# Weight sums of the io projection by accumulating DMA, mask setup moved to GpSimd scratch, and extra issue-order edges

A Trainium2 kernel in Tile, reviewed for correctness before it was run.

## The reference

~~~python
import jax, jax.numpy as jnp
from jax import lax
import numpy as np
D_MODEL = 1024
BATCH = 1
SEQ = 2048
DEPTH = 1
CHUNK = 64
POOL_WIDTH = D_MODEL // 2
POOL_WINDOWS = (2, 4, 8, 16)
POOL_GROUPS = len(POOL_WINDOWS)
POOL_GROUP_DIM = POOL_WIDTH // POOL_GROUPS
HGRN_HEAD_DIM = 128
HGRN_HEADS = (D_MODEL // 2) // HGRN_HEAD_DIM
HGRN_WIDTH = HGRN_HEADS * HGRN_HEAD_DIM
N_BRANCHES = 2
IN_COLS = POOL_WIDTH + 4 * HGRN_WIDTH + N_BRANCHES * D_MODEL
D_FF = 128 * ((8 * D_MODEL // 3 + 127) // 128)
CONV_WIDTH = 3
EPS = 1e-6
kernel_name = "hybrid_pool_hgrn2_convglu_trunk"
def rmsnorm(x, g):
    xf = x.astype(jnp.float32)
    y = xf * lax.rsqrt(jnp.mean(xf * xf, axis=-1, keepdims=True) + EPS) * g.astype(jnp.float32)
    return y.astype(x.dtype)
def pool_mixer(u, pool_w, pool_scale):
    B, S, _ = u.shape
    ug = u.reshape(B, S, POOL_GROUPS, POOL_GROUP_DIM).astype(jnp.float32)
    cs = jnp.cumsum(ug, axis=1)
    t = jnp.arange(1, S + 1, dtype=jnp.float32)
    outs = []
    for g, w in enumerate(POOL_WINDOWS):
        c_pad = jnp.pad(cs[:, :, g], ((0, 0), (w, 0), (0, 0)))
        win_sum = c_pad[:, w:] - c_pad[:, :S]
        count = jnp.minimum(t, float(w))[None, :, None]
        outs.append(win_sum / count - ug[:, :, g])
    pooled = jnp.stack(outs, axis=2).astype(u.dtype)
    mixed = jnp.einsum('bsgc,gcd->bsgd', pooled, pool_w).reshape(B, S, POOL_WIDTH)
    return mixed * pool_scale
def hgrn2_mixer(zq, zf, zi, zo, lb, norm_g):
    B, S, _ = zq.shape
    n_chunks = S // CHUNK
    H, Dh = HGRN_HEADS, HGRN_HEAD_DIM
    def heads(a):
        return a.reshape(B, S, H, Dh).astype(jnp.float32)
    q = jax.nn.silu(heads(zq))
    lbh = lb.reshape(H, Dh).astype(jnp.float32)
    f = lbh + (1.0 - lbh) * jax.nn.sigmoid(heads(zf))
    log_f = jnp.log(f)
    k = 1.0 - f
    v = heads(zi)
    def to_chunks(a):
        return a.reshape(B, n_chunks, CHUNK, H, Dh).transpose(1, 0, 3, 2, 4)
    causal = jnp.tril(jnp.ones((CHUNK, CHUNK), dtype=bool))
    def step(state, xs):
        qc, kc, vc, gc = xs
        b = jnp.cumsum(gc, axis=2)
        diff = b[:, :, :, None, :] - b[:, :, None, :, :]
        decay = jnp.exp(jnp.where(causal[:, :, None], diff, -jnp.inf))
        attn = jnp.einsum('bhtk,bhtsk,bhsk->bhts', qc, decay, kc)
        o = (jnp.einsum('bhts,bhsv->bhtv', attn, vc)
             + jnp.einsum('bhtk,bhkv->bhtv', qc * jnp.exp(b), state))
        b_last = b[:, :, -1:, :]
        new_state = (jnp.exp(b_last[:, :, 0, :])[..., None] * state
                     + jnp.einsum('bhsk,bhsv->bhkv', kc * jnp.exp(b_last - b), vc))
        return new_state, o
    s0 = jnp.zeros((B, H, Dh, Dh), jnp.float32)
    _, o = lax.scan(step, s0, (to_chunks(q), to_chunks(k), to_chunks(v), to_chunks(log_f)))
    o = o.transpose(1, 0, 3, 2, 4).reshape(B, S, H, Dh)
    o = o * lax.rsqrt(jnp.mean(o * o, axis=-1, keepdims=True) + EPS) * norm_g.astype(jnp.float32)
    o = o * jax.nn.silu(heads(zo))
    return o.reshape(B, S, HGRN_WIDTH).astype(zq.dtype)
def conv_glu_ffn(x, w_up, conv_w, conv_b, w_down):
    S = x.shape[1]
    h = x @ w_up
    hp = jnp.pad(h, ((0, 0), (CONV_WIDTH - 1, 0), (0, 0)))
    hc = sum(conv_w[j] * hp[:, j:j + S] for j in range(CONV_WIDTH)) + conv_b
    val, gate = jnp.split(hc, 2, axis=-1)
    return (jax.nn.silu(gate) * val) @ w_down
def setup_inputs(seed: int = 0) -> dict:
    key = jax.random.key(seed)
    ks = jax.random.split(key, 20)
    f32 = jnp.float32
    nrm = lambda k, shape, scale: (jax.random.normal(k, shape, f32) * scale).astype(f32)
    L = DEPTH
    return {
        "x": nrm(ks[0], (BATCH, SEQ, D_MODEL), 1.0),
        "norm1_g": 1.0 + nrm(ks[1], (L, D_MODEL), 0.02),
        "w_in": nrm(ks[2], (L, D_MODEL, IN_COLS), D_MODEL ** -0.5),
        "b_gate": nrm(ks[3], (L, N_BRANCHES * D_MODEL), 0.01),
        "pool_w": nrm(ks[4], (L, POOL_GROUPS, POOL_GROUP_DIM, POOL_GROUP_DIM), POOL_GROUP_DIM ** -0.5),
        "pool_scale": 1.0 + nrm(ks[5], (L, POOL_WIDTH), 0.02),
        "lb_logits": nrm(ks[6], (L, HGRN_WIDTH), 1.0),
        "hgrn_norm_g": 1.0 + nrm(ks[7], (L, HGRN_HEAD_DIM), 0.02),
        "w_pa": nrm(ks[8], (L, POOL_WIDTH, D_MODEL), POOL_WIDTH ** -0.5),
        "w_pb": nrm(ks[9], (L, HGRN_WIDTH, D_MODEL), HGRN_WIDTH ** -0.5),
        "w_o": nrm(ks[10], (L, D_MODEL, D_MODEL), D_MODEL ** -0.5),
        "norm2_g": 1.0 + nrm(ks[11], (L, D_MODEL), 0.02),
        "w_up": nrm(ks[12], (L, D_MODEL, 2 * D_FF), D_MODEL ** -0.5),
        "conv_w": nrm(ks[13], (L, CONV_WIDTH, 2 * D_FF), CONV_WIDTH ** -0.5),
        "conv_b": nrm(ks[14], (L, 2 * D_FF), 0.01),
        "w_down": nrm(ks[15], (L, D_FF, D_MODEL), D_FF ** -0.5),
        "final_g": 1.0 + nrm(ks[16], (D_MODEL,), 0.02),
    }
def reference(x, norm1_g, w_in, b_gate, pool_w, pool_scale, lb_logits, hgrn_norm_g,
              w_pa, w_pb, w_o, norm2_g, w_up, conv_w, conv_b, w_down, final_g):
    B, S, _ = x.shape
    lb_soft = jax.nn.softmax(lb_logits.astype(jnp.float32), axis=0)
    lb_cum = jnp.cumsum(lb_soft, axis=0)
    lower_bounds = lb_cum - lb_cum[0:1]
    splits = np.cumsum([POOL_WIDTH, HGRN_WIDTH, HGRN_WIDTH, HGRN_WIDTH, HGRN_WIDTH]).tolist()
    for l in range(DEPTH):
        xn = rmsnorm(x, norm1_g[l])
        z = xn @ w_in[l]
        u_pool, zq, zf, zi, zo, zg = jnp.split(z, splits, axis=-1)
        gates = jax.nn.sigmoid(zg + b_gate[l]).reshape(B, S, N_BRANCHES, D_MODEL)
        ya = pool_mixer(u_pool, pool_w[l], pool_scale[l]) @ w_pa[l]
        yb = hgrn2_mixer(zq, zf, zi, zo, lower_bounds[l], hgrn_norm_g[l]) @ w_pb[l]
        merged = gates[:, :, 0] * ya + gates[:, :, 1] * yb
        x = x + merged @ w_o[l]
        x = x + conv_glu_ffn(rmsnorm(x, norm2_g[l]), w_up[l], conv_w[l], conv_b[l], w_down[l])
    return rmsnorm(x, final_g)
_drawn_inputs = setup_inputs
def setup_inputs(seed=0):
    import zlib
    import numpy as np
    out = dict(_drawn_inputs(seed))
    spreads = {}
    factors = {'norm1_g': 3.888,
     'b_gate': 25.754,
     'pool_scale': 21.117,
     'hgrn_norm_g': 25.895,
     'norm2_g': 15.143,
     'conv_b': 31.219,
     'final_g': 8.174}
    for name, (base, spread) in spreads.items():
        noise = np.random.default_rng([zlib.crc32(name.encode()), seed]).standard_normal(out[name].shape)
        drawn = base * np.exp(spread * noise) if base else spread * noise
        out[name] = __import__('jax').numpy.asarray(drawn.astype(out[name].dtype))
    for name, factor in factors.items():
        out[name] = (out[name] * factor).astype(out[name].dtype)
    return out
~~~

## The kernel before

This version passed the check below.

Parts that the change does not touch are left out, as marked.

~~~python
from contextlib import ExitStack
import numpy as np
import concourse.bacc as bacc
import concourse.bass as bass
import concourse.tile as tile
from concourse import mybir
from concourse._compat import with_exitstack
from concourse.bass_utils import run_bass_kernel_spmd
F32 = mybir.dt.float32
F32R = mybir.dt.float32r
U8 = mybir.dt.uint8
AF = mybir.ActivationFunctionType
ALU = mybir.AluOpType
AX = mybir.AxisListType
P = 128
SEQ = 2048
D = 1024
KD = D // P
HEADS = 4
WIDTH = 512
C_U, C_Q, C_F, C_G = 0, 512, 1024, 1536
WINDOWS = (2, 4, 8, 16)
D_FF = 2816
MF = D_FF // P
EPS = 1e-6
TB = 512
NT = TB // P
SB = 1024
R_FORM = ("P1", "P2", "P4")
R_OUT = ("P1", "P6", "P5", "P7", "P4", "P3", "P2")
R_OUT_BANK = {"P1": "A", "P6": "B", "P5": "A", "P7": "B", "P4": "B", "P3": "A", "P2": "A"}
R_OUT_NEW = ("P1", "P6", "P5", "P3", "P2")
R_OUT_ADD = {"P1": ((1, 0, -1), (1, 1, 1), (0, 0, 1), (0, 1, -1)), "P6": ((1, 1, 1),),
             "P5": ((0, 1, 1), (1, 1, -1)), "P7": ((0, 1, -1),), "P4": ((0, 0, 1),),
             "P3": ((1, 1, -1),), "P2": ((1, 0, -1),)}
R_DN = ("P1", "P6", "P2", "P7", "P5", "P4", "P3")
R_DN_BANK = {"P1": "A", "P6": "B", "P2": "A", "P7": "B", "P5": "A", "P4": "B", "P3": "A"}
R_DN_NEW = ("P1", "P6", "P5")
R_DN_ADD = {"P1": ((1, 1, 1), (0, 0, 1), (0, 1, -1)), "P6": ((1, 1, 1),), "P2": ((1, 0, -1),),
            "P7": ((0, 1, -1),), "P5": ((0, 1, 1),), "P4": ((0, 0, 1),), "P3": ((1, 1, -1),)}
OUT = R_OUT, R_OUT_BANK, R_OUT_NEW, R_OUT_ADD
DOWN = R_DN, R_DN_BANK, R_DN_NEW, R_DN_ADD
ORDER = ("P1", "P6", "P5", "P7", "P2", "P4", "P3")
IO_ORDER = ("P1", "P2", "P6", "P5", "P7", "P4", "P3")
FORM = {"P1": "B11", "P2": "B21", "P3": "B22", "P4": "T4", "P5": "T1", "P6": "T2", "P7": "T3"}
FIRST = ("P1", "P6", "P5")
BANK = {"P1": "X", "P2": "X", "P6": "Z", "P7": "Z", "P4": "Z", "P5": "V", "P3": "V"}
PROJ = (("fq", 0), ("g", 0), ("u", 0), ("fq", 1), ("g", 1), ("g", 2), ("fq", 2), ("g", 3),
        ("u", 1), ("g", 4), ("fq", 3), ("g", 5), ("g", 6), ("g", 7))
M_ORDER = (0, 4, 1, 5, 2, 6, 3, 7)
N_SLOTS = 77
N_RUN = 3
N_HEADS = 2
GO_AT = 3
LEAD = 5
X_AT = 1
WARM = 24, 5
GO_IO = (("P2", 1), ("P2", 0))
G_POOL = 4
O_AT, O_LAG = 4, 1
FIN_WAIT = 4
AHEAD = 3
N_RAW = 8
GROUP = 4
SUM_LAG = 7
N_OPS = 6
LOOKAHEAD = 4
MM_PER_TICK = 6
@with_exitstack
def tile_trunk(
    ctx: ExitStack,
    tc: tile.TileContext,
# ... lines 73 to 84 left out
):
    nc = tc.nc
    pe, act, dve, pool, sp = nc.tensor, nc.scalar, nc.vector, nc.gpsimd, nc.sync
    const = ctx.enter_context(tc.tile_pool(name="const", bufs=1))
    small = ctx.enter_context(tc.tile_pool(name="small", bufs=8))
    rawp = ctx.enter_context(tc.tile_pool(name="rawp", bufs=N_RAW))
    opsp = ctx.enter_context(tc.tile_pool(name="opsp", bufs=N_OPS))
    slots = ctx.enter_context(tc.tile_pool(name="slots", bufs=N_SLOTS))
    dram = ctx.enter_context(tc.tile_pool(name="dram", bufs=1, space=bass.MemoryType.DRAM))
    banks = ctx.enter_context(tc.tile_pool(name="banks", bufs=8, space=bass.MemoryType.PSUM))
    def slot(name, cols=TB, dt=F32):
        return slots.tile([P, cols], dt, tag="s", name=name, padded_shape=[P, 528])
    def bank(name, cols=512):
        return banks.tile([P, cols], F32, tag="b", name=name, padded_shape=[P, 512])
# ... lines 99 to 101 left out
    count = [0, None]
    class Task:
        def __init__(self, gen):
            self.gen = gen
            self.wait = 0
# ... lines 107 to 120 left out
    def join(task):
        while task.live:
            task.step()
    def mm(*args, **kw):
        count[1] = pe.matmul(*args, **kw)
        count[0] += 1
        if count[0] % MM_PER_TICK == 0:
            tick()
    class Raw:
        def __init__(self, src):
            self.src = src
            self.tile = None
            self.last = 0
    class Stream:
        def __init__(self):
            self.raws = []
            self.ops = []
            self.n_raw = 0
            self.tiles = []
            self.next = 0
            self.done = 0
            self.pins = {}
            self.stop = None
        def raw(self, src):
            r = Raw(src)
            self.raws.append(r)
            return r
        def op(self, key, fn, raws):
            for r in raws:
                r.last = len(self.ops)
            self.ops.append((key, fn, raws))
        def load(self):
            r = self.raws[self.n_raw]
            r.tile = rawp.tile([P, 512], F32, tag="raw", name=f"raw{self.n_raw}")
            src = r.src
            if callable(src):
                store_kept()
                src = src()
            sp.dma_start(r.tile, src)
            self.n_raw += 1
        def load_ahead(self):
            j = len(self.tiles)
            while self.n_raw < len(self.raws):
                if self.n_raw >= N_RAW and self.raws[self.n_raw - N_RAW].last >= j:
                    return
                src = self.raws[self.n_raw].src
                if callable(src) and src() is None:
                    return
                self.load()
        def convert(self):
            j = len(self.tiles)
            key, fn, raws = self.ops[j]
            while any(r.tile is None for r in raws):
                self.load()
            store_kept()
            v = fn(f"w{j}")
            t = opsp.tile([P, 2, 512], F32R, tag="ops", name=f"ops{j}")
            n = int(np.prod(v.shape[1:]))
            hi, lo = t[:, 0, :n], t[:, 1, :n]
            if len(v.shape) == 3:
                hi = hi.rearrange("p (a b) -> p a b", a=v.shape[1])
                lo = lo.rearrange("p (a b) -> p a b", a=v.shape[1])
            self.mark = act.copy(hi, v)
            low = self.low = dve.tensor_tensor(lo, v, f32(hi), ALU.subtract)
            if j in self.pins:
                for ins, other in zip((self.mark, low), self.pins[j]):
                    behind(ins, other)
            self.tiles.append((key, t))
            self.load_ahead()
        def advance(self, n):
            for _ in range(n):
# ... lines 192 to 194 left out
                self.convert()
        def get(self, key):
            j = self.next
            while len(self.tiles) <= j:
# ... lines 199 to 206 left out
    def behind(ins, other):
        tc.add_manual_dep(ins.ins, other.ins.name, mybir.DependencyInfo(
            mybir.DependencyClass.NoSync, mybir.DependencyReason.DATA), reason="behind")
    urgent = [None]
    def first(ins):
        urgent[0] = ins
    def second(ins):
        if urgent[0] is not None:
            behind(ins, urgent[0])
        return ins
    def in_turn(ins):
        tc.add_manual_dep(ins.ins, count[1].ins.name, mybir.DependencyInfo(
            mybir.DependencyClass.NoSync, mybir.DependencyReason.SCHED_ONLY), reason="in turn")
    stream = Stream()
    class Sums:
        def __init__(self, name, groups):
            self.name, self.groups = name, groups
            self.where = {}
# ... lines 225 to 229 left out
        def make(self, g):
            n = len(self.groups[g][0])
            for k in ("s1", "s2", "s3", "s4"):
                nm = f"{self.name}{g}{k}"
                self.t[g, k] = dram.tile([P, n, 512], F32, tag=nm, name=nm)
# ... lines 235 to 252 left out
    def grouped(src, mv, mg, names):
# ... lines 254 to 258 left out
        return names, [part(mv, 0), part(mv, 1), part(mg, 0), part(mg, 1)]
    kept, keeping = {}, []
    def keep(key, t):
        nm = "kw" + "".join(str(c) for c in np.ravel(key[1])) + f"{key[0]}{key[2]}"
        kept[key] = dram.tile([P, 512], F32, tag=nm, name=nm)
        keeping.append((kept[key], t))
    def store_kept():
        while keeping:
            sp.dma_start(*keeping.pop(0))
    def plan_one(key, src):
        r = stream.raw(src)
        stream.op(key, lambda nm, r=r: r.tile, [r])
    SUM_OF = {"P5": "s1", "P6": "s2", "P7": "s3", "P3": "s4"}
    def plan_io(b0):
        for p in IO_ORDER:
            for k in range(4):
                q = [w_io[k, :, c * 512 : (c + 1) * 512] for c in (0, 3, 1, 2)]
                one = {"P1": 0, "P2": 1, "P4": 3}
                if p in one:
                    plan_one("io", q[one[p]])
                    continue
                if b0:
                    plan_one("io", lambda k=k, p=p: kept["io", k, p])
                    continue
                if p == "P5":
                    plan_one("io", lambda k=k: kept.get(("io", k, "P5")))
                    continue
                raws = [stream.raw(q[i]) for i in {"P6": (2, 3, 0), "P7": (2, 0), "P3": (1,)}[p]]
                if p == "P3":
                    raws.append(stream.raw(lambda k=k: kept.get(("io", k, "P6"))))
                def fn(nm, k=k, p=p, raws=raws):
                    t = raws[0].tile
                    for i, r in enumerate(raws[1:]):
                        t2 = slot(f"{nm}s{i}")
                        dve.tensor_tensor(t2, t, r.tile, ALU.add)
                        t = t2
                        keep(("io", k, "P5" if p == "P6" and not i else p), t)
                    return t
                stream.op("io", fn, raws)
    def plan_unit(key, src, kind, i, order, b0):
        mv, mg = proj_tiles(kind, i)
        if b0:
            unit = sums_of_unit(src, mv, mg, lambda p: lambda: kept["in", (kind, i), SUM_OF[p]])
        else:
            unit = weights_of_unit(src[mv], src[mg], (kind, i))
        for p in order:
            fn, raws = unit[p]()
            stream.op(key, fn, raws)
    def plan_mixer(b0):
        plan_io(b0)
# ... lines 309 to 324 left out
    def sums_of_unit(src, mv, mg, made):
        q = quarters(src[mv], src[mg])
        one = {"P1": q[0], "P2": q[1], "P4": q[3]}
        def plan(p):
            r = stream.raw(one[p] if p in one else made(p))
            return (lambda nm: r.tile), [r]
        return {p: (lambda p=p: plan(p)) for p in ORDER}
    def weights_of_unit(src_v, src_g, unit):
        src = quarters(src_v, src_g)
        raws, tmp = {}, {}
        def raw(i):
            if i not in raws:
                raws[i] = stream.raw(src[i])
            return raws[i]
        def comb(nm, key, x0, x1):
            t = slot(f"{nm}{key}")
            pool.tensor_tensor(t, x0, x1, ALU.add)
            tmp[key] = t
            keep(("in", unit, key), t)
            return t
        def plan(p):
            if p == "P5":
                return (lambda nm: tmp["s1"]), []
            rs = [raw(i) for i in {"P1": (0,), "P2": (1,), "P4": (3,), "P6": (0, 2, 3),
                                   "P7": (0, 2), "P3": (1,)}[p]]
            def fn(nm):
                t = [r.tile for r in rs]
                if p == "P6":
                    comb(nm, "s1", t[1], t[2])
                    return comb(nm, "s2", tmp["s1"], t[0])
                if p == "P7":
                    return comb(nm, "s3", t[1], t[0])
                if p == "P3":
                    return comb(nm, "s4", tmp["s2"], t[0])
                return t[0]
            return fn, rs
        return {p: (lambda p=p: plan(p)) for p in ORDER}
    def up_order():
        heads = [(0, 1), (2, 3), (4, 5)][:N_HEADS]
        res = [(m, p) for p in ("P1", "P2") for ms in heads for m in ms]
        res += [(m, p) for ms in heads for p in ("P6", "P5", "P7", "P4", "P3") for m in ms]
        rest = [(7 * m + 2 * i, m, p) for m in range(2 * N_HEADS, MF)
                for i, p in enumerate(ORDER)]
# ... lines 368 to 377 left out
    R_Q = (1, 2, 0, 3)
    R_ONE = {"P3": 1, "P2": 2, "P1": 3}
# ... lines 380 to 387 left out
    R_SUM = {"P5": "s1", "P6": "s2", "P7": "s3", "P4": "s4"}
# ... lines 389 to 433 left out
    ident = const.tile([P, P], F32, tag="ident", name="ident")
    pool.memset(ident, 0.0)
    pool.affine_select(out=ident, in_=ident, compare_op=ALU.not_equal, fill=1.0, base=0,
                       pattern=[[-1, P]], channel_multiplier=1)
    offs = []
    at = 0
# ... lines 440 to 443 left out
    cols = const.tile([P, at], F32, tag="cols", name="cols")
# ... lines 445 to 451 left out
    negs = const.tile([P, 16], F32, tag="negs", name="negs")
    pool.tensor_scalar(negs, cols[:, :16], -1.0, None, ALU.mult)
    neghalf = const.tile([P, 4], F32, tag="neghalf", name="neghalf")
    pool.memset(neghalf, -0.5)
    lbt = const.tile([P, 4, 4], F32, tag="lbt", name="lbt")
    masks = {}
    inv = const.tile([P, 4, 16], F32, tag="inv", name="inv")
    uhist = const.tile([P, 4, 16], F32, tag="uhist", name="uhist")
    hist = const.tile([P, 2 * MF, 2], F32, tag="hist", name="hist")
    state = {}
    state_at = {(0, h) for h in range(HEADS)}
    for h in range(HEADS):
        for par in range(2):
            state[h, par] = const.tile([P, P], F32, tag=f"st{h}_{par}", name=f"st{h}_{par}")
    def setup_task():
        pool.memset(uhist, 0.0)
        pool.iota(inv[:, 3], pattern=[[1, 16]], base=1, channel_multiplier=0,
                  allow_small_or_imprecise_dtypes=True)
        for g, w in enumerate(WINDOWS):
            pool.tensor_scalar(inv[:, g], inv[:, 3], float(w), None, ALU.min)
        flat_inv = inv.rearrange("p a b -> p (a b)")
        dve.reciprocal(flat_inv, flat_inv)
        yield 1
        keys = [(h, h, 0, h) for h in (1, 2, 4, 16)]
        keys += [(8 * h + t, 2 * h, t * h, h) for h in (4, 16) for t in range(2)]
        for key, x, off, w in keys:
            nb = 64 // x
            mf = slot(f"mf{key}", 64)
            pool.memset(mf, 1.0)
            v = mf.rearrange("p (b h) -> p b h", h=x)
            pool.affine_select(out=v, in_=v, pattern=[[-2 * x, nb], [0, x]],
                               compare_op=ALU.is_ge, fill=0.0, base=-off, channel_multiplier=1)
            pool.affine_select(out=v, in_=v, pattern=[[2 * x, nb], [0, x]],
                               compare_op=ALU.is_ge, fill=0.0, base=off + w - 1,
                               channel_multiplier=-1)
            m8 = const.tile([P, 64], U8, tag=f"m{key}", name=f"m{key}")
            yield 2
            dve.tensor_copy(m8, mf)
            masks[key] = m8.rearrange("p (b h) -> p b h", h=x)
        for t in range(2):
            mf = slot(f"mfd{t}", 64)
            pool.memset(mf, 0.0)
            pool.affine_select(out=mf, in_=mf, compare_op=ALU.not_equal, fill=1.0, base=-t,
                               pattern=[[-2, 64]], channel_multiplier=1)
            m8 = const.tile([P, 64], U8, tag=f"md{t}", name=f"md{t}")
            yield 2
            dve.tensor_copy(m8, mf)
            masks[-1 - t] = m8.unsqueeze(1)
        pool.memset(hist, 0.0)
        for h in range(HEADS):
            pool.memset(state[h, 0], 0.0)
    setup = []
    last_split = [None]
    def split(src, name, on_pool=False):
        hi = slot(name + "h", TB, F32R)
        lo = slot(name + "l", TB, F32R)
        if on_pool:
            up = pool.tensor_scalar(hi, src, 1.0, 0.0, ALU.mult, ALU.add)
        else:
            up = act.copy(hi, src)
        low = dve.tensor_tensor(lo, src, f32(hi), ALU.subtract)
        last_split[0] = up, low
        return hi, lo
    def chain_t(ps, w_of, xs, start=True, stop=True):
        n = len(xs)
        for k in range(n):
# ... lines 518 to 521 left out
            mm(ps, wl, xh, start=False, stop=stop and k == n - 1)
    def n_step(ps, w, xk, j, first, last, mark=None, **kw):
        xh, xl = xk
        a, b = xh[:, j * P : (j + 1) * P], xl[:, j * P : (j + 1) * P]
        mm(ps, a, w[:, 0], start=first, stop=False, **kw)
        if mark is not None:
            behind(count[1], mark)
        mm(ps, a, w[:, 1], start=False, stop=False, **kw)
        mm(ps, b, w[:, 0], start=False, stop=last, **kw)
    def warm(n, other=None):
        ps = bank("warm", P)
        for _ in range(n):
            ins = pe.transpose(ps, ident, ident)
            if other is not None:
                behind(ins, other)
    def rstd_of(ssq, n, scale, name):
        r = small.tile([P, 4], F32, tag="rstd", name=name)
        pool.tensor_scalar(r[:, :n], ssq, scale, EPS, ALU.mult, ALU.add)
        pool.tensor_tensor(r[:, :n], r[:, :n], neghalf[:, :n], ALU.pow)
        return r
    def row_rstd(halves, junk, name):
        ss = small.tile([P, 4], F32, tag="ssq", name=name + "ss")
        for hf in range(2):
            act.activation(junk[hf], halves[hf], AF.Square, scale=1.0 / 32.0,
                           accum_out=ss[:, hf : hf + 1])
            if not hf:
                pool.tensor_scalar(ss[:, 2:3], ss[:, 0:1], EPS, None, ALU.add)
        r = small.tile([P, 4], F32, tag="rstd", name=name + "r")
        pool.tensor_tensor(r[:, 1:2], ss[:, 1:2], ss[:, 2:3], ALU.add)
        pool.tensor_tensor(r[:, :1], r[:, 1:2], neghalf[:, :1], ALU.pow)
        return r
    def norm_rows(src, name, xs, after, lag=1):
        for j in range(NT):
            while (src, j) not in ready:
                yield 1
            halves = [xt[src, j, c] for c in range(2)]
            t = [slot(f"{name}xs{j}_{hf}") for hf in range(2)]
            r = row_rstd(halves, t, f"{name}{j}")
            if lag:
# ... lines 561 to 568 left out
    def transposed(xs, k, name, gain, ps=None):
        if ps is None:
            ps = bank(f"{name}t{k}")
            for j in range(NT):
# ... lines 573 to 576 left out
    def spill_rows(b):
        def after(j):
            for hf in range(2):
                t = xt.pop((("m", b), j, hf))
                d = dram.tile([P, 512], F32, tag=f"dx{b}_{j}_{hf}", name=f"dx{b}_{j}_{hf}")
                sp.dma_start(d, t)
                x2d[b, j, hf] = d
        return after
    def forms_a_task(src, gain, forms, full, after=lambda j: None, early=False):
        name = f"{src[0]}{src[1]}_"
        xs = {}
# ... lines 588 to 594 left out
        if early:
            warm(WARM[0])
        yield from norm_rows(src, name, xs, rows)
        yield 6
        def scaled(k, key, ps):
            hi, lo = (slot(f"{name}f{k}{c}", TB, F32R) for c in "hl")
            up = act.activation(hi, ps, AF.Copy, scale=col(gain + k))
            low = dve.scalar_tensor_tensor(lo, ps, col(gain + k), f32(hi), ALU.mult,
                                           ALU.subtract)
            forms[key].append((hi, lo))
            return up, low
        for k in range(len(pts)):
            stream.pins[k + 2] = scaled(k, "B11", pts[k])
# ... lines 608 to 628 left out
    def forms_b_task(src, gain, forms, full, after, go, early):
        name = f"{src[0]}{src[1]}_"
        xs = {}
        while early and not forms["B21"]:
            yield 1
        yield from norm_rows(src, name, xs, after, int(early))
        while not go():
            yield 2
        t1, b12, b22 = [], [], []
        def turned(k):
            ps = bank(f"{name}t{k}")
            for j in range(NT):
                ins = transpose(ps, xs, j, k)
            forms.setdefault("turned", []).append(ins)
            return ps
        def minus(key, k, ps, x1, c=None, op=ALU.subtract):
            t = slot(f"{name}{key}{k}")
            c = gain + (k if c is None else c)
            dve.scalar_tensor_tensor(t, ps, col(c), x1, ALU.mult, op)
            return t
        t3 = []
        for k in range(4):
# ... lines 651 to 659 left out
            if src[0] == "m":
                t = slot(f"{name}t3{k}")
                pool.tensor_tensor(t, full["B11"][k], t2, ALU.subtract)
                t3.append(t)
            elif not early:
                t3.append(minus("t3", k, p12, b22[k], op=ALU.add))
            forms["T2"].append(split(t2, f"{name}T2{k}"))
# ... lines 667 to 671 left out
        for k in range(4):
            if early:
                t = slot(f"{name}t3{k}")
                dve.tensor_tensor(t, full["B11"][k], full["T2"][k], ALU.subtract)
                t3.append(t)
            forms["T3"].append(split(t3[k], f"{name}T3{k}"))
            if early:
                stream.pins[20] = last_split[0]
            yield 1
        for k in range(4):
            while len(full["B21"]) <= k:
                yield 4
            t4 = slot(f"{name}t4{k}")
            ins = dve.tensor_tensor(t4, full["B21"][k], full["T2"][k], ALU.subtract)
            while early and k and len(forms.get("u3", ())) < 4:
                yield 1
            if early and k > 1:
                behind(ins, forms["u3"][3])
            forms["T4"].append(split(t4, f"{name}T4{k}"))
            if early and k == 1:
                behind(last_split[0][1], forms["u3"][3])
            if early and k:
                stream.pins[20 + k] = last_split[0]
                while len(stream.tiles) <= 20 + k:
                    stream.convert()
                stream.stop = 21 + k if k < 3 else None
                forms["low"] = stream.low
            if src[0] == "x" and not early:
                forms["B22"].append(split(b22[k], f"{name}B22{k}"))
            yield 1
        while len(forms["B22"]) < 4:
            k = len(forms["B22"])
            while early and len(forms.get("gate", ())) < 4:
                yield 1
            forms["B22"].append(split(b22[k], f"{name}B22{k}"))
            if early:
                behind(last_split[0][1], forms["gate"][3])
            yield 1
    x2d = {}
    def forms_of(kind, b, gain, after=lambda b: lambda j: None, early=False, go=lambda: True):
        forms = {k: [] for k in ("B11", "B21", "B22", "T1", "T2", "T3", "T4", "task")}
        full = {k: [] for k in ("B11", "B21", "T2")}
        first = Task(forms_a_task((kind, b), gain, forms, full, after(b), early))
        forms["task"].append(first)
        late = Task(forms_b_task((kind, b + 1), gain, forms, full, after(b + 1), go, early))
        return forms, first, late
    def need(forms, key, late):
        task = forms["task"][0] if key in ("B11", "B21") else late
# ... lines 720 to 722 left out
    def pool_task(b, g, u, w_mix, md):
        add = pool if g % 2 == 0 else dve
        w = WINDOWS[g]
        pool.tensor_copy(u[:, 1:16], uhist[:, g, 1:16])
        pool.tensor_copy(uhist[:, g, 1:16], u[:, 513:528])
        s = u
        k = 1
# ... lines 730 to 738 left out
        p = slot(f"p{b}_{g}")
        dve.scalar_tensor_tensor(p, s[:, 16:528], 1.0 / w, u[:, 16:528], ALU.mult, ALU.subtract)
        if b == 0:
            dve.tensor_tensor(p[:, :16], s[:, 16:32], inv[:, g], ALU.mult)
            dve.tensor_tensor(p[:, :16], p[:, :16], u[:, 16:32], ALU.subtract)
        pl = split(p, f"pl{b}_{g}")
        yield 6
# ... lines 746 to 753 left out
    def spill(t, name):
        d = dram.tile([P, TB], F32, tag=name, name=name)
# ... lines 756 to 761 left out
    def hgrn_task(b, h, d, q, vd, zd, od):
# ... lines 763 to 922 left out
        so = small.tile([P, 4], F32, tag="so", name=f"so{b}_{h}")
# ... lines 924 to 941 left out
    def value(dst, a, ps):
        if a is None:
            act.copy(dst, ps)
            return
        t, how = a
        if how == "from":
            return dve.tensor_tensor(dst, ps, t, ALU.subtract)
        return dve.tensor_tensor(dst, t, ps, ALU.add if how == "add" else ALU.subtract)
    class Unit:
        def __init__(self, name, key, emit):
            self.name, self.key, self.emit = name, key, emit
            self.bank = {}
            self.t = {}
        def tmp(self, k):
            t = slot(f"{self.name}_{k}")
            self.t[k] = t
            return t
        def multiply(self, p, forms, late):
            xs = need(forms, FORM[p], late)
            w = stream.get(self.key)
            kb = BANK[p]
            if kb not in self.bank:
                self.bank[kb] = bank(f"{self.name}_{kb}")
            ps = self.bank[kb]
            before = count[1]
            for k in range(4):
                wh, wl = w[:, 0, k * P : (k + 1) * P], w[:, 1, k * P : (k + 1) * P]
                xh, xl = xs[k]
                mm(ps, wh, xh, start=p in FIRST and k == 0, stop=False, skip_group_check=True)
                if k == 0 and self.key == "up":
                    behind(count[1], before)
                mm(ps, wh, xl, start=False, stop=False, skip_group_check=True)
                mm(ps, wl, xh, start=False, stop=k == 3, skip_group_check=True)
            stream.used(1)
        def after(self, p):
            bk, t = self.bank, self.t
            if p == "P1":
                act.copy(self.tmp("e1"), bk["X"])
            elif p == "P6":
                first(dve.tensor_tensor(self.tmp("u2"), t["e1"], bk["Z"], ALU.subtract))
            elif p == "P2":
                self.emit(0, 0, None, bk["X"])
            elif p == "P7":
                first(dve.tensor_tensor(self.tmp("u3"), bk["Z"], t["e1"], ALU.subtract))
                self.emit(1, 1, (t["u3"], "add"), bk["V"])
            elif p == "P4":
                self.emit(1, 0, (t["e1"], "from"), bk["Z"])
            elif p == "P3":
                self.emit(0, 1, (t["u2"], "sub"), bk["V"])
    class Rows:
        def __init__(self, name, key, how, nk, form, acc, ahead=0):
            self.name, self.key, self.nk, self.form, self.acc = name, key, nk, form, acc
            self.order, self.bank_of, self.new, self.adds = how
            self.ahead = ahead
            self.steps = [(p, k) for p in self.order for k in range(nk)]
            self.made = 0
            self.a, self.raw, self.ps = {}, {}, {}
        def get(self, step):
            if step not in self.raw:
                self.raw[step] = self.form(*step)
            return self.raw[step]
        def make(self, upto):
            while self.made < min(upto, len(self.steps)):
                for step in self.steps[self.made : self.made + 1 + self.ahead]:
                    self.get(step)
                p, k = self.steps[self.made]
                self.a[p, k] = split(self.get((p, k)), f"{self.name}_{p}_{k}")
                self.made += 1
        def run(self, p, hold=0, each=lambda k: None, done=lambda j: None, apart=False):
            i, nk, b = self.order.index(p), self.nk, self.bank_of[p]
            new = p in self.new
# ... lines 1013 to 1015 left out
            def step(j, k, w, other=None):
                n_step(ps[j], w, self.a[p, k], j, new and k == 0, k == nk - 1, other,
                       skip_group_check=True)
                if k == nk - 1:
                    for hf, c, sg in self.adds[p]:
                        t = self.acc[hf, j, c]
                        dve.tensor_tensor(t, t, ps[j], ALU.add if sg > 0 else ALU.subtract)
                    done(j)
            for k in range(nk - hold):
                self.make(i * nk + k + LEAD)
                w = stream.get(self.key)
                for j in range(NT):
                    step(j, k, w)
                stream.used(1)
                each(k)
            if hold:
                self.make((i + 1) * nk + LEAD - 1)
                ws = [stream.get(self.key) for k in range(nk - hold, nk)]
                for j in range(NT):
                    for n, k in enumerate(range(nk - hold, nk)):
                        step(j, k, ws[n], count[1] if apart and j and not n else None)
                stream.used(hold)
    def add_forms(two, forms, k, name, store=lambda p, t: None, sums=True, pin=lambda i: None,
                  eng=pool):
        def comb(p, x0, x1, op):
            if (p, k) in forms or x0 is None or x1 is None:
                return
            t = slot(f"{name}_{p}_{k}")
# ... lines 1044 to 1050 left out
        if not sums:
            return
        comb("P7", two.get((1, 0)), two.get((0, 0)), ALU.subtract)
        comb("P5", two.get((0, 0)), two.get((0, 1)), ALU.subtract)
        comb("P6", forms.get(("P5", k)), two.get((1, 0)), ALU.subtract)
        comb("P3", forms.get(("P6", k)), two.get((1, 1)), ALU.add)
    def proj_io(b0, forms, late, vd, zd):
        bk = {}
        e1, u2, u3 = {}, {}, {}
        def temp(d, key, j):
            d[j] = slot(f"io{b0}_{key}_{j}")
            return d[j]
        def out_v(hf, j, a):
            t = slot(f"v{b0}_{hf}_{j}")
            ins = value(t, a, bk["Y" if hf == 0 else "V"][j])
            if not (b0 or hf):
                behind(ins, stream.low)
            sp.dma_start(vd[hf][:, j, :], t)
        def out_z(hf, j, a):
            t = slot(f"z{b0}_{hf}_{j}")
            ins = value(t, a, bk["Z" if hf == 0 else "V"][j])
            act.activation(t, t, AF.Silu)
            sp.dma_start(zd[hf][:, j, :], t)
            return ins
        def after(p, j):
            if p == "P1":
                act.copy(temp(e1, "e1", j), bk["X"][j])
            elif p == "P2":
                out_v(0, j, (e1[j], "add"))
            elif p == "P6":
                dve.tensor_tensor(temp(u2, "u2", j), e1[j], bk["Z"][j], ALU.subtract)
            elif p == "P7":
                ins = dve.tensor_tensor(temp(u3, "u3", j), bk["Z"][j], e1[j], ALU.subtract)
                forms.setdefault("u3", []).append(ins)
                if b0:
                    out_z(1, j, (u3[j], "add"))
            elif p == "P4":
                out_z(0, j, (e1[j], "from"))
            elif p == "P3":
                out_v(1, j, (u2[j], "sub"))
        for p in IO_ORDER:
            if p == "P7" and not b0:
                setup.append(Task(setup_task()))
            xs = need(forms, FORM[p], late)
            kb = "Y" if p == "P2" else BANK[p]
            if kb not in bk:
                bk[kb] = [bank(f"io{b0}_{kb}_{j}") for j in range(NT)]
            for k in range(4):
                if (p, k) == GO_IO[b0 > 0]:
                    go_io[0] = True
                mark = None
                if p == "P2" and not b0:
# ... lines 1103 to 1106 left out
                    while len(stream.tiles) < min(10 + k, 12):
                        stream.convert()
                if (p, k, b0) == ("P7", 0, 0):
                    stream.stop = 21
                if (p, k, b0) == ("P4", 1, 0):
                    forms["gate"] = [out_z(1, j, (u3[j], "add")) for j in range(NT)]
                    behind(forms["gate"][0], forms["low"])
                w = stream.get("io")
                if (p, k, b0) == ("P1", 0, 0):
                    xh, xl = xs[0]
                    for n in range(3):
                        for j in range(NT):
                            mm(bk[kb][j], (xl if n == 2 else xh)[:, j * P : (j + 1) * P],
                               w[:, n % 2], start=n == 0, stop=False, skip_group_check=True)
                    stream.used(1)
                    continue
                for j in range(NT):
                    n_step(bk[kb][j], w, xs[k], j, p in FIRST + ("P2",) and k == 0, k == 3,
                           mark if k > 1 or j > 1 else None, skip_group_check=True)
                    if k == 3:
                        after(p, j)
                stream.used(1)
    def mixer(b0, forms, late):
        vd = [dram.tile([P, NT, 512], F32, tag=f"vd{b0}_{hf}", name=f"vd{b0}_{hf}")
              for hf in range(2)]
        zd = [dram.tile([P, NT, 512], F32, tag=f"zd{b0}_{hf}", name=f"zd{b0}_{hf}")
# ... lines 1133 to 1135 left out
        if b0 == 0:
            join(setup[0])
            prep.append(Task(prepare()))
        queue = []
        taken = [0]
        def runner():
            while taken[0] < 2 * HEADS:
                if queue:
                    taken[0] += 1
                    yield from hgrn_task(*queue.pop(0))
                else:
                    yield 1
        runners = [Task(runner()) for _ in range(N_RUN)]
        fq = {}
        def emit_fq(h):
            def emit(s, hf, a, ps):
                t = slot(f"{'fq'[s]}{b0 + hf}_{h}")
                fq[h, s, hf] = t
                if s == 0:
                    if a is None:
                        act.activation(t, ps, AF.Sigmoid)
                    else:
# ... lines 1158 to 1309 left out
    def ffn(b0, forms, late):
# ... lines 1311 to 1322 left out
        def emit_up(m):
# ... lines 1324 to 1338 left out
            def glu(hf):
# ... lines 1340 to 1348 left out
                def store(p, t):
                    name = f"dg{b0}_{p}_{k}"
                    d = dram.tile([P, TB], F32, tag=name, name=name)
# ... lines 1352 to 1382 left out
        def square(hf, j, c, scale=1.0):
            if (hf, j) not in fss:
                fss[hf, j] = small.tile([P, 4], F32, tag="fss", name=f"fss{b0}_{hf}_{j}")
# ... lines 1386 to 1393 left out
        def final_last(hf, j):
# ... lines 1395 to 1401 left out
            r = small.tile([P, 4], F32, tag="rstd", name=f"f{b0}_{hf}_{j}r")
# ... lines 1403 to 1450 left out
        EARLY = {"P5": 1, "P7": 2, "P2": 4, "P4": 6, "P3": 7}
# ... lines 1452 to 1526 left out
def kernel(**inputs):
# ... lines 1528 to 1561 left out
    aps = [nc.dram_tensor(n, v.shape, F32, kind="ExternalInput").ap() for n, v in feed.items()]
    out = nc.dram_tensor("out_0", (SEQ, D), F32, kind="ExternalOutput").ap()
# ... lines 1564 to 1568 left out
~~~

## The change

The P7 and P3 weight combinations of the io projection are formed by loading one operand (for P7 a quarter, for P3 the kept P6) into a raw tile and letting a GpSimd DMA add the other, so VectorE loses eight additions and the stream loses eight raw tiles. The mask setup builds its fp32 masks in the still unused `hist` and `uhist` and converts them on GpSimd, behind the last row-norm root. Further NoSync edges keep late T4 work behind the first `u3` of the up projection, and the P4 outputs behind the newest operand split.

~~~diff
--- before.py
+++ after.py
@@ -59,8 +59,9 @@
 G_POOL = 4
 O_AT, O_LAG = 4, 1
 FIN_WAIT = 4
 AHEAD = 3
+ADD_LAG = 3
 N_RAW = 8
 GROUP = 4
 SUM_LAG = 7
 N_OPS = 6
@@ -126,12 +127,17 @@
         count[0] += 1
         if count[0] % MM_PER_TICK == 0:
             tick()
     class Raw:
-        def __init__(self, src):
+        def __init__(self, src, plus=None):
             self.src = src
+            self.plus = plus
             self.tile = None
             self.last = 0
+        def add(self):
+            if self.plus is not None:
+                pool.dma_start(self.tile, self.plus, accum_op=ALU.add)
+                self.plus = None
     class Stream:
         def __init__(self):
             self.raws = []
             self.ops = []
@@ -140,10 +146,10 @@
             self.next = 0
             self.done = 0
             self.pins = {}
             self.stop = None
-        def raw(self, src):
-            r = Raw(src)
+        def raw(self, src, plus=None):
+            r = Raw(src, plus)
             self.raws.append(r)
             return r
         def op(self, key, fn, raws):
             for r in raws:
@@ -156,9 +162,14 @@
             if callable(src):
                 store_kept()
                 src = src()
             sp.dma_start(r.tile, src)
+            if r.plus is not None:
+                Task(self.add_later(r))
             self.n_raw += 1
+        def add_later(self, r):
+            yield ADD_LAG
+            r.add()
         def load_ahead(self):
             j = len(self.tiles)
             while self.n_raw < len(self.raws):
                 if self.n_raw >= N_RAW and self.raws[self.n_raw - N_RAW].last >= j:
@@ -171,8 +182,10 @@
             j = len(self.tiles)
             key, fn, raws = self.ops[j]
             while any(r.tile is None for r in raws):
                 self.load()
+            for r in raws:
+                r.add()
             store_kept()
             v = fn(f"w{j}")
             t = opsp.tile([P, 2, 512], F32R, tag="ops", name=f"ops{j}")
             n = int(np.prod(v.shape[1:]))
@@ -282,18 +295,24 @@
                     continue
                 if p == "P5":
                     plan_one("io", lambda k=k: kept.get(("io", k, "P5")))
                     continue
-                raws = [stream.raw(q[i]) for i in {"P6": (2, 3, 0), "P7": (2, 0), "P3": (1,)}[p]]
-                if p == "P3":
-                    raws.append(stream.raw(lambda k=k: kept.get(("io", k, "P6"))))
+                if p == "P6":
+                    raws = [stream.raw(q[i]) for i in (2, 3, 0)]
+                elif p == "P7":
+                    raws = [stream.raw(q[2], q[0])]
+                else:
+                    raws = [stream.raw(lambda k=k: kept.get(("io", k, "P6")), q[1])]
                 def fn(nm, k=k, p=p, raws=raws):
+                    if p != "P6":
+                        keep(("io", k, p), raws[0].tile)
+                        return raws[0].tile
                     t = raws[0].tile
                     for i, r in enumerate(raws[1:]):
                         t2 = slot(f"{nm}s{i}")
                         dve.tensor_tensor(t2, t, r.tile, ALU.add)
                         t = t2
-                        keep(("io", k, "P5" if p == "P6" and not i else p), t)
+                        keep(("io", k, "P6" if i else "P5"), t)
                     return t
                 stream.op("io", fn, raws)
     def plan_unit(key, src, kind, i, order, b0):
         mv, mg = proj_tiles(kind, i)
@@ -463,11 +482,15 @@
     for h in range(HEADS):
         for par in range(2):
             state[h, par] = const.tile([P, P], F32, tag=f"st{h}_{par}", name=f"st{h}_{par}")
     def setup_task():
-        pool.memset(uhist, 0.0)
-        pool.iota(inv[:, 3], pattern=[[1, 16]], base=1, channel_multiplier=0,
+        scratch = [hist.rearrange("p a b -> p (a b)")[:, :64], uhist.rearrange("p a b -> p (a b)")]
+        def mask_of():
+            scratch.reverse()
+            return scratch[0]
+        ins = pool.iota(inv[:, 3], pattern=[[1, 16]], base=1, channel_multiplier=0,
                   allow_small_or_imprecise_dtypes=True)
+        behind(ins, last_root[0])
         for g, w in enumerate(WINDOWS):
             pool.tensor_scalar(inv[:, g], inv[:, 3], float(w), None, ALU.min)
         flat_inv = inv.rearrange("p a b -> p (a b)")
         dve.reciprocal(flat_inv, flat_inv)
@@ -475,30 +498,31 @@
         keys = [(h, h, 0, h) for h in (1, 2, 4, 16)]
         keys += [(8 * h + t, 2 * h, t * h, h) for h in (4, 16) for t in range(2)]
         for key, x, off, w in keys:
             nb = 64 // x
-            mf = slot(f"mf{key}", 64)
-            pool.memset(mf, 1.0)
+            mf = mask_of()
+            behind(pool.memset(mf, 1.0), ins)
             v = mf.rearrange("p (b h) -> p b h", h=x)
             pool.affine_select(out=v, in_=v, pattern=[[-2 * x, nb], [0, x]],
                                compare_op=ALU.is_ge, fill=0.0, base=-off, channel_multiplier=1)
             pool.affine_select(out=v, in_=v, pattern=[[2 * x, nb], [0, x]],
                                compare_op=ALU.is_ge, fill=0.0, base=off + w - 1,
                                channel_multiplier=-1)
             m8 = const.tile([P, 64], U8, tag=f"m{key}", name=f"m{key}")
             yield 2
-            dve.tensor_copy(m8, mf)
+            pool.tensor_copy(m8, mf)
             masks[key] = m8.rearrange("p (b h) -> p b h", h=x)
         for t in range(2):
-            mf = slot(f"mfd{t}", 64)
-            pool.memset(mf, 0.0)
+            mf = mask_of()
+            behind(pool.memset(mf, 0.0), ins)
             pool.affine_select(out=mf, in_=mf, compare_op=ALU.not_equal, fill=1.0, base=-t,
                                pattern=[[-2, 64]], channel_multiplier=1)
             m8 = const.tile([P, 64], U8, tag=f"md{t}", name=f"md{t}")
             yield 2
-            dve.tensor_copy(m8, mf)
+            pool.tensor_copy(m8, mf)
             masks[-1 - t] = m8.unsqueeze(1)
         pool.memset(hist, 0.0)
+        pool.memset(uhist, 0.0)
         for h in range(HEADS):
             pool.memset(state[h, 0], 0.0)
     setup = []
     last_split = [None]
@@ -533,8 +557,9 @@
         for _ in range(n):
             ins = pe.transpose(ps, ident, ident)
             if other is not None:
                 behind(ins, other)
+    last_root = [None]
     def rstd_of(ssq, n, scale, name):
         r = small.tile([P, 4], F32, tag="rstd", name=name)
         pool.tensor_scalar(r[:, :n], ssq, scale, EPS, ALU.mult, ALU.add)
         pool.tensor_tensor(r[:, :n], r[:, :n], neghalf[:, :n], ALU.pow)
@@ -547,9 +572,9 @@
             if not hf:
                 pool.tensor_scalar(ss[:, 2:3], ss[:, 0:1], EPS, None, ALU.add)
         r = small.tile([P, 4], F32, tag="rstd", name=name + "r")
         pool.tensor_tensor(r[:, 1:2], ss[:, 1:2], ss[:, 2:3], ALU.add)
-        pool.tensor_tensor(r[:, :1], r[:, 1:2], neghalf[:, :1], ALU.pow)
+        last_root[0] = pool.tensor_tensor(r[:, :1], r[:, 1:2], neghalf[:, :1], ALU.pow)
         return r
     def norm_rows(src, name, xs, after, lag=1):
         for j in range(NT):
             while (src, j) not in ready:
@@ -681,9 +706,13 @@
         for k in range(4):
             while len(full["B21"]) <= k:
                 yield 4
             t4 = slot(f"{name}t4{k}")
+            while src[0] == "m" and k > 1 and not forms.get("u3"):
+                yield 1
             ins = dve.tensor_tensor(t4, full["B21"][k], full["T2"][k], ALU.subtract)
+            if src[0] == "m" and k > 1:
+                behind(ins, forms["u3"][0])
             while early and k and len(forms.get("u3", ())) < 4:
                 yield 1
             if early and k > 1:
                 behind(ins, forms["u3"][3])
@@ -957,8 +986,9 @@
             self.t[k] = t
             return t
         def multiply(self, p, forms, late):
             xs = need(forms, FORM[p], late)
+            self.forms = forms
             w = stream.get(self.key)
             kb = BANK[p]
             if kb not in self.bank:
                 self.bank[kb] = bank(f"{self.name}_{kb}")
@@ -981,9 +1011,11 @@
                 first(dve.tensor_tensor(self.tmp("u2"), t["e1"], bk["Z"], ALU.subtract))
             elif p == "P2":
                 self.emit(0, 0, None, bk["X"])
             elif p == "P7":
-                first(dve.tensor_tensor(self.tmp("u3"), bk["Z"], t["e1"], ALU.subtract))
+                ins = dve.tensor_tensor(self.tmp("u3"), bk["Z"], t["e1"], ALU.subtract)
+                first(ins)
+                self.forms.setdefault("u3", []).append(ins)
                 self.emit(1, 1, (t["u3"], "add"), bk["V"])
             elif p == "P4":
                 self.emit(1, 0, (t["e1"], "from"), bk["Z"])
             elif p == "P3":
@@ -1084,9 +1116,11 @@
                 forms.setdefault("u3", []).append(ins)
                 if b0:
                     out_z(1, j, (u3[j], "add"))
             elif p == "P4":
-                out_z(0, j, (e1[j], "from"))
+                ins = out_z(0, j, (e1[j], "from"))
+                if not b0:
+                    behind(ins, stream.low)
             elif p == "P3":
                 out_v(1, j, (u2[j], "sub"))
         for p in IO_ORDER:
             if p == "P7" and not b0:
~~~

## The check

The check is the build for the chip, then a run in the instruction-level simulator with its race detector on. The run must end, and the outputs must be finite and agree with the reference within bounds. The ways it can end:

A. it passes
B. a data race: two accesses to the same memory (SBUF, PSUM or DRAM) that nothing orders, a PSUM bank conflict among them
C. a semaphore race: a wait that different increments can meet, or an increment or clear that is not ordered with a wait and can change what the wait sees
D. deadlock or hang: instructions wait on each other for ever, whether the build finds the cycle, the simulator stops, or the run times out
E. NaN or inf turns up in an output or on the way
F. wrong values: finite, but they differ from the reference by more than the check allows
G. a read of memory that was never written or still holds another tile's data, or an access out of bounds
H. the build refuses the kernel: no space, an operand or instruction that the hardware rules do not allow, or a check of the builder such as low-precision accumulation
I. the chip stops the program with an error

## The review, before the run

**Accumulating DMA (least trusted).** `load()` issues `sp.dma_start(r.tile, src)`. Later `pool.dma_start(self.tile, self.plus, accum_op=ALU.add)` writes the same tile, so Tile sees a write after a write and waits for the load's full completion. The DMA page of the Trainium skill allows accumulation only from GpSimd, and both sides are fp32 `[128, 512]`, so there is no cast.

`add()` clears `plus`, so it runs exactly once. `convert()` calls `r.add()` before `fn`, so a late or lost `add_later` task cannot leave a tile unsummed. Reads by `act.copy` and the `lo` subtract come after it in code.

**Values.** P7 was q[2]+q[0] and still is. P3 was q[1]+kept P6 and is now kept P6 plus q[1], which gives the same fp32 sum. P6 still keeps P5 at i=0 and P6 at i=1. P7 and P3 are kept from the raw tile after the add, so the second half reads correct copies.

**Raw tile reuse against the kept store.** The raws are now P1 0–3, P2 4–7, P6 8–19, P5 20–23, P7 24–27, P4 28–31, P3 32–35.
- Raws 32–35 take the slots of 24–27. Their sources are callable, so `store_kept()` comes before the load.
- Raws 40–43 take the slots of 32–35 and have plain sources. After op 24, `load_ahead` emits load 40 before the store of raw 32, which comes only at the next `convert`.
- The release of raw 32 depends on all its accessors, that store included, so load 40 waits for its slot. The store needs only the accumulate and a DRAM tile with its own tag, so it can go ahead of the load. Nothing it needs leads back to raw 40, so there is neither a cycle nor a stale read.

**P3 source.** `kept["io", k, "P6"]` exists after ops 8–11, and `load()` flushes stores before reading it.

**Scratch masks.** `hist` is 44·2 = 88 columns, of which 64 are used. `uhist` is exactly 64. Each mask is memset, selected and copied, all on GpSimd, and the two buffers alternate. Both are zeroed at the end of `setup_task`. `join(setup[0])` runs in `mixer` before its projection units and pool tasks, so the histories are zero before use. The fp32-to-uint8 copy carries only 0 and 1.

**`last_root`.** Setup starts at P7 of the first io projection. P1 has already needed B11, so `row_rstd` has run and the entry is not None. Iota and root are both on GpSimd.

**T4 wait for the "m" forms.** The task spins for k > 1 until `forms["u3"]` is non-empty. `up_order` runs P7 of units 0 and 1 before P4 of unit 0. Unit 0's Z bank must be read by `after("P7")` before P4 accumulates into it, so the list is filled before `need` asks for T4. T3 is complete before the T4 loop starts, and B22 is asked for only at P3. The io list entries `u3[0..3]` come before any unit appends, so the early indices do not move.

**Slots.** Delaying T4 k=2,3 holds four full tiles (B21, T2) in place of four split tiles. B22 stays four tiles instead of eight for longer. Pressure on the 77 slots does not rise, and the mask tiles no longer take any. `t4` is named before the wait but gets its slot at its first write.

**P4 outputs behind `stream.low`.** Both are VectorE instructions and the edge points backwards in code. At P4 k=3 (op 23) the newest split should be at most op 28. Its operand slot comes from op 22, whose matmuls are already issued and do not wait for `out_z`. There is no loop through PSUM either, since the later matmuls of P4 k=3 write other Z banks.

**SBUF.** About 162.6 KB of slots, 16.4 KB of raws, 24.6 KB of operands and roughly 8 KB of constants and small tiles stay under 208 KiB, which leaves the DMA scratch. The change allocates nothing new there.

**Remaining doubt.** Two points rest on text not shown: how the scheduler treats the late store from a raw tile, and the order of `after` and `need` in the up projection.

Chances: A 0.81, B 0.03, C 0.01, D 0.07, E 0.01, F 0.02, G 0.02, H 0.03, I 0.00.

Forecast: A

## The result

The version passed the check.

## An earlier try

An earlier version of this change deadlocked:

~~~text
DeadlockException: Deadlock detected!
Tile ops191_7022 (needed by I-7023, InstTensorCopy from kernel.py::196) is waiting for a slot of tag 'ops' of pool 'opsp' (bufs=6); all of that tag's slots are held by ops185_6847, ops186_6874, ops187_6903, ops188_6926, ops189_6957, ops190_6990.
Tile raw165_7025 (needed by I-7026, InstDMACopy from kernel.py::165) is waiting for a slot of tag 'raw' of pool 'rawp' (bufs=8); all of that tag's slots are held by raw157_6798, raw158_6822, raw159_6850, raw160_6877, raw161_6906, raw162_6929, raw163_6960, raw164_6993.
If the tiles on a line above must be live at the same time, raise bufs= for their tag or give some of them another tag.
  line 1596, in kernel: with tile.TileContext(nc, schedule_with_timeline_sim=True) as tc:
~~~

From that version to this one:

~~~diff
--- before.py
+++ after.py
@@ -481,49 +481,50 @@
     state_at = {(0, h) for h in range(HEADS)}
     for h in range(HEADS):
         for par in range(2):
             state[h, par] = const.tile([P, P], F32, tag=f"st{h}_{par}", name=f"st{h}_{par}")
     def setup_task():
         scratch = [hist.rearrange("p a b -> p (a b)")[:, :64], uhist.rearrange("p a b -> p (a b)")]
         def mask_of():
             scratch.reverse()
             return scratch[0]
-        pool.iota(inv[:, 3], pattern=[[1, 16]], base=1, channel_multiplier=0,
+        ins = pool.iota(inv[:, 3], pattern=[[1, 16]], base=1, channel_multiplier=0,
                   allow_small_or_imprecise_dtypes=True)
+        behind(ins, last_root[0])
         for g, w in enumerate(WINDOWS):
             pool.tensor_scalar(inv[:, g], inv[:, 3], float(w), None, ALU.min)
         flat_inv = inv.rearrange("p a b -> p (a b)")
         dve.reciprocal(flat_inv, flat_inv)
         yield 1
         keys = [(h, h, 0, h) for h in (1, 2, 4, 16)]
         keys += [(8 * h + t, 2 * h, t * h, h) for h in (4, 16) for t in range(2)]
         for key, x, off, w in keys:
             nb = 64 // x
             mf = mask_of()
-            pool.memset(mf, 1.0)
+            behind(pool.memset(mf, 1.0), ins)
             v = mf.rearrange("p (b h) -> p b h", h=x)
             pool.affine_select(out=v, in_=v, pattern=[[-2 * x, nb], [0, x]],
                                compare_op=ALU.is_ge, fill=0.0, base=-off, channel_multiplier=1)
             pool.affine_select(out=v, in_=v, pattern=[[2 * x, nb], [0, x]],
                                compare_op=ALU.is_ge, fill=0.0, base=off + w - 1,
                                channel_multiplier=-1)
             m8 = const.tile([P, 64], U8, tag=f"m{key}", name=f"m{key}")
             yield 2
-            dve.tensor_copy(m8, mf)
+            pool.tensor_copy(m8, mf)
             masks[key] = m8.rearrange("p (b h) -> p b h", h=x)
         for t in range(2):
             mf = mask_of()
-            pool.memset(mf, 0.0)
+            behind(pool.memset(mf, 0.0), ins)
             pool.affine_select(out=mf, in_=mf, compare_op=ALU.not_equal, fill=1.0, base=-t,
                                pattern=[[-2, 64]], channel_multiplier=1)
             m8 = const.tile([P, 64], U8, tag=f"md{t}", name=f"md{t}")
             yield 2
-            dve.tensor_copy(m8, mf)
+            pool.tensor_copy(m8, mf)
             masks[-1 - t] = m8.unsqueeze(1)
         pool.memset(hist, 0.0)
         pool.memset(uhist, 0.0)
         for h in range(HEADS):
             pool.memset(state[h, 0], 0.0)
     setup = []
     last_split = [None]
     def split(src, name, on_pool=False):
         hi = slot(name + "h", TB, F32R)
@@ -551,33 +552,34 @@
             behind(count[1], mark)
         mm(ps, a, w[:, 1], start=False, stop=False, **kw)
         mm(ps, b, w[:, 0], start=False, stop=last, **kw)
     def warm(n, other=None):
         ps = bank("warm", P)
         for _ in range(n):
             ins = pe.transpose(ps, ident, ident)
             if other is not None:
                 behind(ins, other)
+    last_root = [None]
     def rstd_of(ssq, n, scale, name):
         r = small.tile([P, 4], F32, tag="rstd", name=name)
         pool.tensor_scalar(r[:, :n], ssq, scale, EPS, ALU.mult, ALU.add)
         pool.tensor_tensor(r[:, :n], r[:, :n], neghalf[:, :n], ALU.pow)
         return r
     def row_rstd(halves, junk, name):
         ss = small.tile([P, 4], F32, tag="ssq", name=name + "ss")
         for hf in range(2):
             act.activation(junk[hf], halves[hf], AF.Square, scale=1.0 / 32.0,
                            accum_out=ss[:, hf : hf + 1])
             if not hf:
                 pool.tensor_scalar(ss[:, 2:3], ss[:, 0:1], EPS, None, ALU.add)
         r = small.tile([P, 4], F32, tag="rstd", name=name + "r")
         pool.tensor_tensor(r[:, 1:2], ss[:, 1:2], ss[:, 2:3], ALU.add)
-        pool.tensor_tensor(r[:, :1], r[:, 1:2], neghalf[:, :1], ALU.pow)
+        last_root[0] = pool.tensor_tensor(r[:, :1], r[:, 1:2], neghalf[:, :1], ALU.pow)
         return r
     def norm_rows(src, name, xs, after, lag=1):
         for j in range(NT):
             while (src, j) not in ready:
                 yield 1
             halves = [xt[src, j, c] for c in range(2)]
             t = [slot(f"{name}xs{j}_{hf}") for hf in range(2)]
             r = row_rstd(halves, t, f"{name}{j}")
             if lag:
@@ -699,25 +701,25 @@
                 t3.append(t)
             forms["T3"].append(split(t3[k], f"{name}T3{k}"))
             if early:
                 stream.pins[20] = last_split[0]
             yield 1
         for k in range(4):
             while len(full["B21"]) <= k:
                 yield 4
             t4 = slot(f"{name}t4{k}")
+            while src[0] == "m" and k > 1 and not forms.get("u3"):
+                yield 1
             ins = dve.tensor_tensor(t4, full["B21"][k], full["T2"][k], ALU.subtract)
+            if src[0] == "m" and k > 1:
+                behind(ins, forms["u3"][0])
             while early and k and len(forms.get("u3", ())) < 4:
                 yield 1
-            while src[0] == "m" and k > 1 and not forms.get("u3"):
-                yield 1
-            if src[0] == "m" and k > 1:
-                behind(ins, forms["u3"][0])
             if early and k > 1:
                 behind(ins, forms["u3"][3])
             forms["T4"].append(split(t4, f"{name}T4{k}"))
             if early and k == 1:
                 behind(last_split[0][1], forms["u3"][3])
             if early and k:
                 stream.pins[20 + k] = last_split[0]
                 while len(stream.tiles) <= 20 + k:
                     stream.convert()
~~~

## Which parts matter

Each of these was run through the same check:

- the change without its part at lines 479 to 501 (from `mf = slot(f"mf{key}", 64)`) of the kernel before: read memory that it had not written, or went out of bounds ("RuntimeError: Attempt to read data for sbuf tensor uhist_120 (id: 28) accessed memory that's uninitialized")

## Why

**Direction of the T4 edge.** The earlier try decides most here. It emitted `ins = dve.tensor_tensor(t4, full["B21"][k], full["T2"][k], ALU.subtract)` first. It then spun on `forms.get("u3")` and finally called `behind(ins, forms["u3"][0])`. In code order the t4 subtract came first and the `u3` subtract later, and the edge made the earlier one wait for the later.

Both write fresh tiles from `slot()`, which all share tag "s": t4 directly, `u3` through `self.tmp("u3")`. Tiles of one tag are first written in code order, so `u3` also had to follow t4. By this reading the two waited for each other, and every later tile of tag "s" stood behind them.

The report fits. It names no tile of tag "s", so space there was not the complaint. It shows `ops191` waiting behind `ops185` to `ops190`, and `raw165` behind `raw157` to `raw164`. That is how the operand stream would back up once the matmuls in front cannot be drained.

In the passing version the spin stands before the subtract. `u3` is then already emitted, and the edge points from a later instruction to an earlier one. The `early` path was already safe: it spins at k = 1 after the subtract but ties `ins` only for k > 1.

The other differences between the two tries are the mask copies on GpSimd and the edges behind `last_root` and the iota. No run isolates the T4 order from them. The left-out-part run helps: it had mask copies on VectorE and no memset edges, with the T4 order as it is now, and it got past the build. It used slots for the masks, though, and kept the iota edge.

**Initial value of `uhist`.** The change removes the leading `pool.memset(uhist, 0.0)` and adds one after the masks. Ten masks alternate over `uhist` and `hist`, five each, beginning with `uhist`. The run without the later part put the masks back in slots and lost the new memset too, and it stopped on an uninitialised read of `uhist_120`.

Dropping only the final memset would be quieter. `uhist` would hold the ninth mask, finite zeros and ones, and the pooling history would be wrong without any NaN (not run). `join(setup[0])` puts the zeroing, in code, before the runners that the first `mixer` creates after it.

**Accumulating loads.** `sp.dma_start(r.tile, src)` and `pool.dma_start(self.tile, self.plus, accum_op=ALU.add)` write the same tile, so Tile orders them. `convert()` calls `r.add()` before `fn`, hence before the operand split reads the tile and before `keep` queues its store. `self.plus = None` stops a second addition by `add_later`. Without the call in `convert`, a late task could add after the split had read the tile; without the reset, the quarter could be added twice (neither was run).

**Raw tiles kept for the second half.** P7 and P3 now store straight from a raw tile. Raw 32 is last used by op 24, so load 40 may be emitted before its store is. The release of a raw tile depends on all its accessors, that store included, so the slot is not overwritten early. The pass agrees.

**Filling of the "u3" list.** The spin ends only if `after("P7")` of some unit runs before T4 k = 2 is demanded. `up_order` puts P7 of units 0 and 1 ahead of P4 of unit 0. The loop that calls `multiply` and `after` is among the left-out lines, so the pass is what settles it.

**Not settled.** No run shows whether the P4 edge behind `stream.low`, the iota edge or `ADD_LAG` matters for correctness. They look like scheduling choices.

## On a chip

The Trainium skill's SBUF page says GpSimd cannot write DMA descriptors while VectorE runs an instruction in a 2-port perf mode, so the accumulating DMAs may start late on a chip. The DMA page adds that an accumulate reads its destination and writes it later with nothing holding the bytes, so the chip relies on the full completion wait between the load and the add. That the real timing gains anything rests on nothing shown.

## The review in hindsight

The forecast was right. The deciding steps were "`convert()` calls `r.add()` before `fn`", the zeroing of both scratch buffers before `join(setup[0])` returns, and the argument that `u3` is filled before T4 is demanded.

There is one real gap. For the P4 outputs the review checked that "the edge points backwards in code", but for T4 it only showed that the spin ends. The earlier try would have satisfied much the same argument about the list being filled, and it deadlocked. By the reading above, what separates the two is that the subtract is now emitted after the spin. The review came close with "`t4` is named before the wait but gets its slot at its first write". It did not draw the consequence that `u3` and t4 share tag "s" and must be first written in code order.

The deadlock chance of 0.07 was fair for what was checked. The doubt about a late store from a raw tile was worth stating and proved harmless.

## What to carry to other kernels

When a manual ordering edge is added, check that its target is already emitted at the point where the waiting instruction is created. An edge to a later instruction can close a cycle when both first write tiles of one tag, and the report may then name only other tags that backed up behind it. When a buffer is borrowed as scratch and its initialisation moves to the end, treat the borrowing and the new initialisation as one piece: the run with that piece left out read `uhist` unwritten. For an accumulating DMA, find the line that puts the load's completion before the add and the add before every reader.
